# Whole-tile weight split: raw weight tiles typed float32r with the low part written back in place, the separate low pool removed, and the raw and hi pools resized

A Trainium2 kernel in Tile, reviewed for correctness before it was run.

## The reference

~~~python
import math
import jax, jax.numpy as jnp
from jax import lax
import numpy as np
D_MODEL = 2048
BATCH = 1
SEQ = 256
DEPTH = 1
CHUNK = 64
Q_BLOCK = 128
CONV_WIDTH = D_MODEL // 2
ATTN_WIDTH = D_MODEL - CONV_WIDTH
CONV_KERNEL = 31
N_HEADS = 8
V_HEAD_DIM = ATTN_WIDTH // N_HEADS
QK_HEAD_DIM = V_HEAD_DIM // 2
D_FF = 5632
N_MOD = 9
IN_WIDTH = 2 * CONV_WIDTH + 3 * ATTN_WIDTH
EPS = 1e-6
NEG_INF = -1e30
kernel_name = 'hybrid_conformer_diffattn_macaron_block'
def rms_norm(x, g):
    xf = x.astype(jnp.float32)
    y = xf * lax.rsqrt(jnp.mean(xf * xf, axis=-1, keepdims=True) + EPS)
    return (y * g.astype(jnp.float32)).astype(x.dtype)
def layer_norm(x, g, b):
    xf = x.astype(jnp.float32)
    mu = jnp.mean(xf, axis=-1, keepdims=True)
    xc = xf - mu
    y = xc * lax.rsqrt(jnp.mean(xc * xc, axis=-1, keepdims=True) + EPS)
    return (y * g.astype(jnp.float32) + b.astype(jnp.float32)).astype(x.dtype)
def modulate(h, shift, scale):
    return h * (1 + scale) + shift
def swiglu(h, w_gate, w_up, w_down):
    return (jax.nn.silu(h @ w_gate) * (h @ w_up)) @ w_down
def alibi_slopes():
    return 2.0 ** (-8.0 * (jnp.arange(N_HEADS, dtype=jnp.float32) + 1.0) / N_HEADS)
def lambda_init_fn(layer_idx):
    return 0.8 - 0.6 * math.exp(-0.3 * layer_idx)
def conformer_conv(u, b_in, w_dw, b_dw, ln_g, ln_b):
    u = u + b_in
    a, g = jnp.split(u, 2, axis=-1)
    v = a * jax.nn.sigmoid(g)
    v = lax.conv_general_dilated(
        v, w_dw[:, None, :], window_strides=(1,),
        padding=[(CONV_KERNEL - 1, 0)],
        dimension_numbers=('NWC', 'WIO', 'NWC'),
        feature_group_count=CONV_WIDTH) + b_dw
    return jax.nn.silu(layer_norm(v, ln_g, ln_b))
def diff_attention(q, k, v, lam, subln_g, lam_init):
    B, S = q.shape[0], q.shape[1]
    n_blk = S // Q_BLOCK
    scale = QK_HEAD_DIM ** -0.5
    slopes = alibi_slopes()
    k_pos = jnp.arange(S)
    k_chunk = k_pos // CHUNK
    q_blocks = q.reshape(B, n_blk, Q_BLOCK, N_HEADS, 2, QK_HEAD_DIM).transpose(1, 0, 2, 3, 4, 5)
    def block(args):
        q_blk, i = args
        q_pos = i * Q_BLOCK + jnp.arange(Q_BLOCK)
        s = jnp.einsum('bqhmd,bkhmd->bhmqk', q_blk, k).astype(jnp.float32) * scale
        dist = jnp.abs(q_pos[:, None] - k_pos[None, :]).astype(jnp.float32)
        allowed = k_chunk[None, :] <= (q_pos // CHUNK)[:, None]
        s = jnp.where(allowed, s - slopes[None, :, None, None, None] * dist, NEG_INF)
        p = jax.nn.softmax(s, axis=-1)
        a = p[:, :, 0] - lam * p[:, :, 1]
        return jnp.einsum('bhqk,bkhe->bqhe', a.astype(v.dtype), v)
    o = lax.map(block, (q_blocks, jnp.arange(n_blk)))
    o = o.transpose(1, 0, 2, 3, 4).reshape(B, S, N_HEADS, V_HEAD_DIM)
    o = rms_norm(o, subln_g) * (1.0 - lam_init)
    return o.reshape(B, S, ATTN_WIDTH)
def setup_inputs(seed: int = 0) -> dict:
    key = jax.random.key(seed)
    ks = jax.random.split(key, 26)
    f32 = jnp.float32
    D, L = D_MODEL, DEPTH
    def nrm(k, shape, std):
        return jax.random.normal(k, shape, f32) * std
    return {
        'x': nrm(ks[0], (BATCH, SEQ, D), 1.0),
        'c': nrm(ks[1], (BATCH, D), 1.0),
        'w_ada': nrm(ks[2], (L, D, N_MOD * D), 0.5 * D ** -0.5),
        'b_ada': nrm(ks[3], (L, N_MOD * D), 0.01),
        'g_pre': 1.0 + nrm(ks[4], (L, 3, D), 0.02),
        'g_post': 1.0 + nrm(ks[5], (L, 3, D), 0.02),
        'w_ffn1_gate': nrm(ks[6], (L, D, D_FF), D ** -0.5),
        'w_ffn1_up': nrm(ks[7], (L, D, D_FF), D ** -0.5),
        'w_ffn1_down': nrm(ks[8], (L, D_FF, D), D_FF ** -0.5),
        'w_in': nrm(ks[9], (L, D, IN_WIDTH), D ** -0.5),
        'b_in_conv': nrm(ks[10], (L, 2 * CONV_WIDTH), 0.02),
        'w_dw': nrm(ks[11], (L, CONV_KERNEL, CONV_WIDTH), CONV_KERNEL ** -0.5),
        'b_dw': nrm(ks[12], (L, CONV_WIDTH), 0.02),
        'conv_ln_g': 1.0 + nrm(ks[13], (L, CONV_WIDTH), 0.02),
        'conv_ln_b': nrm(ks[14], (L, CONV_WIDTH), 0.02),
        'lam_q1': nrm(ks[15], (L, QK_HEAD_DIM), 0.1),
        'lam_k1': nrm(ks[16], (L, QK_HEAD_DIM), 0.1),
        'lam_q2': nrm(ks[17], (L, QK_HEAD_DIM), 0.1),
        'lam_k2': nrm(ks[18], (L, QK_HEAD_DIM), 0.1),
        'subln_g': 1.0 + nrm(ks[19], (L, V_HEAD_DIM), 0.02),
        'w_out': nrm(ks[20], (L, CONV_WIDTH + ATTN_WIDTH, D), (CONV_WIDTH + ATTN_WIDTH) ** -0.5),
        'w_ffn2_gate': nrm(ks[21], (L, D, D_FF), D ** -0.5),
        'w_ffn2_up': nrm(ks[22], (L, D, D_FF), D ** -0.5),
        'w_ffn2_down': nrm(ks[23], (L, D_FF, D), D_FF ** -0.5),
    }
def reference(x, c, w_ada, b_ada, g_pre, g_post, w_ffn1_gate, w_ffn1_up, w_ffn1_down,
              w_in, b_in_conv, w_dw, b_dw, conv_ln_g, conv_ln_b,
              lam_q1, lam_k1, lam_q2, lam_k2, subln_g, w_out,
              w_ffn2_gate, w_ffn2_up, w_ffn2_down):
    B, S = x.shape[0], x.shape[1]
    split_pts = [2 * CONV_WIDTH, 2 * CONV_WIDTH + ATTN_WIDTH, 2 * CONV_WIDTH + 2 * ATTN_WIDTH]
    for l in range(DEPTH):
        lam_init = lambda_init_fn(l)
        mod = (jax.nn.silu(c) @ w_ada[l] + b_ada[l])[:, None, :]
        sh1, sc1, gt1, sh2, sc2, gt2, sh3, sc3, gt3 = jnp.split(mod, N_MOD, axis=-1)
        h = modulate(rms_norm(x, g_pre[l, 0]), sh1, sc1)
        x = x + 0.5 * gt1 * rms_norm(swiglu(h, w_ffn1_gate[l], w_ffn1_up[l], w_ffn1_down[l]), g_post[l, 0])
        h = modulate(rms_norm(x, g_pre[l, 1]), sh2, sc2)
        proj = h @ w_in[l]
        u_conv, q, k, v = jnp.split(proj, split_pts, axis=-1)
        y_conv = conformer_conv(u_conv, b_in_conv[l], w_dw[l], b_dw[l], conv_ln_g[l], conv_ln_b[l])
        q = q.reshape(B, S, N_HEADS, 2, QK_HEAD_DIM)
        k = k.reshape(B, S, N_HEADS, 2, QK_HEAD_DIM)
        v = v.reshape(B, S, N_HEADS, V_HEAD_DIM)
        lam = (jnp.exp(jnp.sum(lam_q1[l].astype(jnp.float32) * lam_k1[l].astype(jnp.float32)))
               - jnp.exp(jnp.sum(lam_q2[l].astype(jnp.float32) * lam_k2[l].astype(jnp.float32)))
               + lam_init)
        y_attn = diff_attention(q, k, v, lam, subln_g[l], lam_init)
        y_mix = jnp.concatenate([y_conv, y_attn], axis=-1) @ w_out[l]
        x = x + gt2 * rms_norm(y_mix, g_post[l, 1])
        h = modulate(rms_norm(x, g_pre[l, 2]), sh3, sc3)
        x = x + 0.5 * gt3 * rms_norm(swiglu(h, w_ffn2_gate[l], w_ffn2_up[l], w_ffn2_down[l]), g_post[l, 2])
    return x
_drawn_inputs = setup_inputs
def setup_inputs(seed=0):
    import zlib
    import numpy as np
    out = dict(_drawn_inputs(seed))
    spreads = {}
    factors = {'b_ada': 3.969,
     'g_pre': 6.218,
     'g_post': 7.78,
     'b_in_conv': 22.445,
     'b_dw': 8.0,
     'conv_ln_g': 36.788,
     'conv_ln_b': 37.711,
     'lam_q1': 4.996,
     'lam_k1': 6.773,
     'lam_q2': 5.318,
     'lam_k2': 8.0,
     'subln_g': 34.344}
    for name, (base, spread) in spreads.items():
        noise = np.random.default_rng([zlib.crc32(name.encode()), seed]).standard_normal(out[name].shape)
        drawn = base * np.exp(spread * noise) if base else spread * noise
        out[name] = __import__('jax').numpy.asarray(drawn.astype(out[name].dtype))
    for name, factor in factors.items():
        out[name] = (out[name] * factor).astype(out[name].dtype)
    return out
~~~

## The kernel before

This version passed the check below.

~~~python
import math
from contextlib import ExitStack
import concourse.bass as bass
import concourse.tile as tile
from concourse import mybir
from concourse.masks import make_identity
from concourse._compat import with_exitstack
F32 = mybir.dt.float32
F32R = mybir.dt.float32r
AF = mybir.ActivationFunctionType
ALU = mybir.AluOpType
AX = mybir.AxisListType
PSUM = bass.MemoryType.PSUM
P = 128
D = 2048
S = 256
NT = S // P
NK = D // P
DFF = 5632
NFF = DFF // P
CW = 1024
NC_ = CW // P
KW = 31
NH = 8
DH = 64
EPS = 1e-6
NEG = -1e30
LAM_INIT = 0.8 - 0.6 * math.exp(-0.3 * 0)
SCALE = DH ** -0.5
NMOD = 9
C_C = 0
C_BADA = C_C + NK
C_GPRE = C_BADA + NMOD * NK
C_GPOST = C_GPRE + 3 * NK
C_BIN = C_GPOST + 3 * NK
C_WDW = C_BIN + 2 * NC_
C_BDW = C_WDW + NC_ * KW
C_LNG = C_BDW + NC_
C_LNB = C_LNG + NC_
C_SUB = C_LNB + NC_
C_END = C_SUB + 1
FF_GROUPS = [(0, 12), (12, 24), (24, 36), (36, 44)]
NF = (24, 2, 6)
HM, HC, HV = 4, 3, 2
SET = (6, 2, 6)
CUTS = (4, 8, 12, NK)
EVERY1 = 1.25
TAPS = (3, 3, 3, 3)
MIXC = 2
LATE = 1.4
LEAD = 2
FLIP = 1
LASTC = 3
N_LAST = 2
ANCH = 0
RAW = 5
HI = 4
TMP = 4
BIG = 46
@with_exitstack
def block_kernel(ctx: ExitStack, tc: tile.TileContext, x, cols, lamv, wada,
                 wk1, wgu1, wd1, wkc, wqk, wv, wo, wk2, wgu2, wd2, out):
    nc = tc.nc
    pool = lambda name, bufs, **k: ctx.enter_context(tc.tile_pool(name=name, bufs=bufs, **k))
    cp = pool("const", 1)
    rawp = pool("raw", RAW)
    hip = pool("hi", HI)
    lop = pool("lo", HI)
    bp = pool("big", BIG)
    tp = pool("tmp", TMP)
    sp = pool("small", 4)
    ps = pool("ps", 8, space=PSUM)
    n_name = [0]
    def nm(s):
        n_name[0] += 1
        return f"{s}_{n_name[0]}"
    def bank():
        return ps.tile([P, 512], F32, tag="ps", name=nm("ps"))
    def big(dt=F32):
        return bp.tile([P, 512], dt, tag="big", name=nm("big"))
    def tmp(dt=F32):
        return tp.tile([P, 512], dt, tag="tmp", name=nm("tmp"))
    def small(n, tag):
        return sp.tile([P, n], F32, tag=tag, name=nm(tag))
    par = cp.tile([P, C_END], F32, tag="par", name="par")
    nc.sync.dma_start(par, cols)
    xt = [cp.tile([P, D], F32, tag=f"x{t}", name=f"x{t}") for t in range(NT)]
    for u in range(2):
        for t in range(NT):
            cs = slice(u * 1024, (u + 1) * 1024)
            nc.sync.dma_start(xt[t][:, cs], x[t * P:(t + 1) * P, cs])
    ident = cp.tile([P, P], F32, tag="ident", name="ident")
    make_identity(nc, ident)
    csil = cp.tile([P, NK], F32, tag="csil", name="csil")
    nc.scalar.activation(csil, par[:, C_C:C_C + NK], AF.Silu)
    for m in (1, 4, 7):
        c0 = C_BADA + m * NK
        nc.vector.tensor_scalar(out=par[:, c0:c0 + NK], in0=par[:, c0:c0 + NK], scalar1=1.0, scalar2=None,
                                op0=ALU.add)
    crow = cp.tile([P, D], F32, tag="crow", name="crow")
    gs = cp.tile([P, 3 * NK], F32, tag="gs", name="gs")
    sh = cp.tile([P, 3 * NK], F32, tag="sh", name="sh")
    gt = cp.tile([P, 3 * NK], F32, tag="gt", name="gt")
    def rows_of(col4):
        b = bank()
        for j in range(4):
            nc.tensor.transpose(b[:, j * P:(j + 1) * P], col4[:, j:j + 1].broadcast_to([P, P]), ident)
        return b
    last_dve = [None]
    def behind_dve(f, *a):
        with tc.issue_after(last_dve[0].ins):
            return f(*a)
    begin = tc.manual_schedule(engines={mybir.EngineType.DVE, mybir.EngineType.Activation})
    begin.__enter__()
    for u in range(4):
        last_dve[0] = nc.vector.tensor_copy(crow[:, u * 512:(u + 1) * 512], rows_of(csil[:, u * 4:(u + 1) * 4]))
    fill = []
    n_fill = [0]
    def load(src, w=2048):
        raw = rawp.tile([P, 2048], F32, tag="raw", name=nm("raw"))
        nc.sync.dma_start(raw[:, :w], src)
        return raw
    def split(raw, half, w=1024):
        r = raw[:, half * w:(half + 1) * w]
        hi = hip.tile([P, 1024], F32R, tag="hi", name=nm("hi"))
        nc.scalar.copy(hi[:, :w], r)
        lo = lop.tile([P, 1024], F32R, tag="lo", name=nm("lo"))
        ins = nc.vector.tensor_tensor(out=lo[:, :w], in0=r, in1=hi[:, :w].bitcast(F32), op=ALU.subtract)
        if fill:
            with tc.issue_after(ins.ins):
                for f in fill[:n_fill[0]]:
                    f()
            del fill[:n_fill[0]]
        return hi, lo
    def split_act(v, w=512):
        hi = big(F32R)
        nc.scalar.copy(hi[:, :w], v[:, :w])
        lo = big(F32R)
        nc.vector.tensor_tensor(out=lo[:, :w], in0=v[:, :w], in1=hi[:, :w].bitcast(F32),
                                op=ALU.subtract)
        return hi, lo
    def ada_chunk(m, kt):
        raw = load(wada[m * NK + kt])
        acc = small(1, "acc")
        nc.vector.scalar_tensor_tensor(out=raw, in0=raw, scalar=1.0, in1=crow, op0=ALU.mult, op1=ALU.mult,
                                       accum_out=acc)
        l, kind = divmod(m, 3)
        c0 = l * NK + kt
        bias = par[:, C_BADA + m * NK + kt:C_BADA + m * NK + kt + 1]
        if kind == 0:
            nc.vector.tensor_tensor(out=sh[:, c0:c0 + 1], in0=acc, in1=bias, op=ALU.add)
        else:
            dst, g = (gs, C_GPRE) if kind == 1 else (gt, C_GPOST)
            nc.vector.scalar_tensor_tensor(out=dst[:, c0:c0 + 1], in0=acc, scalar=bias,
                                           in1=par[:, g + c0:g + c0 + 1], op0=ALU.add, op1=ALU.mult)
    def rsqrt_of(ss, n, width, mul):
        red = small(width, f"rs{width}")
        nc.vector.reduce_sum(red, ss, axis=AX.X)
        return rsqrt_tail(red, n, width, mul)
    def rsqrt_tail(red, n, width, mul):
        k = 1.0 / (mul * mul)
        nc.vector.tensor_scalar(out=red, in0=red, scalar1=k / n, scalar2=k * EPS,
                                op0=ALU.mult, op1=ALU.add)
        sq = small(width, f"sq{width}")
        nc.scalar.activation(sq, red, AF.Sqrt)
        r = small(width, f"ri{width}")
        nc.vector.reciprocal(r, sq)
        return r
    def pre_norm(l, xn, h, kt):
        b = bank()
        for t in range(NT):
            src = xn[t][kt // 4]
            o = (kt % 4) * P
            nc.tensor.transpose(b[:, t * P:(t + 1) * P], src[:, o:o + P], ident)
        v = tmp()
        c = l * NK + kt
        if l and kt % 2 == 0:
            nc.vector.tensor_scalar(out=v[:, :S], in0=b[:, :S], scalar1=gs[:, c:c + 1],
                                    scalar2=sh[:, c:c + 1], op0=ALU.mult, op1=ALU.add)
        else:
            nc.scalar.activation(v[:, :S], b[:, :S], AF.Identity, bias=sh[:, c:c + 1], scale=gs[:, c:c + 1])
        both = big(F32R)
        nc.scalar.copy(both[:, :S], v[:, :S])
        last_dve[0] = nc.vector.tensor_tensor(out=both[:, S:], in0=v[:, :S], in1=both[:, :S].bitcast(F32),
                                              op=ALU.subtract)
        h.append(both)
    cols512 = lambda a, u: a[:, u * 512:(u + 1) * 512]
    def sum_sq(a, out_):
        j = tmp()
        nc.scalar.activation(j, a, AF.Square, accum_out=out_)
    def normed(t, ss):
        r = rsqrt_of(ss, D, 1, 1.0)
        row = []
        for u in range(4):
            b = big()
            if u % 2:
                nc.scalar.activation(b, cols512(xt[t], u), AF.Copy, scale=r)
            else:
                i = nc.vector.tensor_scalar(out=b, in0=cols512(xt[t], u), scalar1=r, scalar2=None, op0=ALU.mult)
                if u == 0:
                    last_dve[0] = i
            row.append(b)
        return row
    def close(t, y, ss, mul, final):
        ry = rsqrt_of(ss[t], D, 1, mul)
        ssx = small(4, f"ssx{t}")
        for u in range(4):
            xs = cols512(xt[t], u)
            o = tmp() if final else xs
            nc.vector.scalar_tensor_tensor(out=o, in0=y[t][u], scalar=ry, in1=xs, op0=ALU.mult, op1=ALU.add)
            if final:
                nc.sync.dma_start(out[t * P:(t + 1) * P, u * 512:(u + 1) * 512], o)
            else:
                sum_sq(xs, ssx[:, u:u + 1])
        return None if final else normed(t, ssx)
    last_mm = [None]
    def mm3(o, a, b, first, last):
        (ah, al), (bh, bl) = a, b
        nc.tensor.matmul(o, ah, bh, start=first, stop=False)
        nc.tensor.matmul(o, ah, bl, start=False, stop=False)
        last_mm[0] = nc.tensor.matmul(o, al, bh, start=False, stop=last)
    def behind(f, *a):
        with tc.issue_after(last_mm[0].ins):
            f(*a)
    def s_tile(src, h):
        raw = load(src)
        b = bank()
        for half in range(2):
            wh, wl = split(raw, half)
            for k8 in range(8):
                kt = half * 8 + k8
                ws = slice(k8 * P, (k8 + 1) * P)
                mm3(b[:, :S], (wh[:, ws], wl[:, ws]), (h[kt][:, :S], h[kt][:, S:]), kt == 0, kt == NK - 1)
        return b
    class Front:
        def __init__(self, w, h, n, behind=None):
            self.w, self.h, self.n, self.behind = w, h, n, behind
            self.per = 2048 // (2 * n * P)
            self.sum = None
        def step(self, kt, first, last):
            n, per = self.n, self.per
            if first:
                self.banks = [bank() for _ in range(n)]
            if kt % per == 0:
                self.raw = load(self.w[kt // per], per * 2 * n * P)
            hh, hl = self.h[kt][:, :S], self.h[kt][:, S:]
            w = max(n * P, 1024) if per > 1 else n * P
            for half in range(2):
                o = (kt % per) * 2 * n * P + half * n * P
                if o % w == 0:
                    if self.behind is not None and kt < ANCH:
                        with tc.issue_after(self.behind.ins):
                            self.wh, self.wl = split(self.raw, o // w, w)
                    else:
                        self.wh, self.wl = split(self.raw, o // w, w)
                for j in range(n):
                    ws = slice(o % w + j * P, o % w + (j + 1) * P)
                    b = self.banks[j][:, half * S:(half + 1) * S]
                    nc.tensor.matmul(b, self.wh[:, ws], hh, start=first and half == 0, stop=False)
                    nc.tensor.matmul(b, self.wh[:, ws], hl, start=False, stop=False)
                    last_mm[0] = nc.tensor.matmul(b, self.wl[:, ws], hh, start=False,
                                                  stop=last and half == 1)
        def spill(self):
            if self.sum is None:
                self.sum = [big() for _ in range(self.n)]
                for a, b in zip(self.sum, self.banks):
                    nc.scalar.copy(a, b)
            else:
                for a, b in zip(self.sum, self.banks):
                    nc.vector.tensor_tensor(out=a, in0=b, in1=a, op=ALU.add)
        def tiles(self, j):
            b = (self.sum or self.banks)[j]
            return b[:, :S], b[:, S:]
    class MFront:
        def __init__(self, w, h, n):
            self.w, self.h, self.n = w, h, n
            self.sum = None
        def step(self, kt, first, last):
            n = self.n
            if first:
                self.banks = [[bank() for _ in range(NT)] for _ in range(n)]
            for j in range(n):
                i = kt * n + j
                if i % 4 == 0:
                    self.raw = load(self.w[i // 4])
                if i % 2 == 0:
                    self.parts = halves(self.raw, i % 4 // 2)
                for t in range(NT):
                    m_product(self.banks[j][t], t, (self.h[kt][:, :S], self.h[kt][:, S:]), self.parts[i % 2],
                              first, last)
        def spill(self):
            if self.sum is None:
                self.sum = [[big() for _ in range(NT)] for _ in range(self.n)]
                for a, b in zip(self.sum, self.banks):
                    for t in range(NT):
                        nc.scalar.copy(a[t], b[t])
            else:
                for a, b in zip(self.sum, self.banks):
                    for t in range(NT):
                        nc.vector.tensor_tensor(out=a[t], in0=b[t], in1=a[t], op=ALU.add)
        def block(self, j):
            return (self.sum or self.banks)[j]
    def halves(raw, half):
        w = split(raw, half)
        return [tuple(p[:, j * 512:(j + 1) * 512] for p in w) for j in range(2)]
    def m_product(b, t, act, w, first, last):
        ah, al = act
        cs = slice(t * P, (t + 1) * P)
        mm3(b, (ah[:, cs], al[:, cs]), w, first, last)
    def m_unit(srcs, acts, hooks={}, last=True, banks=None, tick=lambda: None):
        first = banks is None
        banks = banks or [bank() for _ in range(NT)]
        n = 4 * len(srcs)
        for ci, s in enumerate(srcs):
            raw = load(s)
            for half in range(2):
                if 2 * ci + half in hooks:
                    hooks[2 * ci + half]()
                elif 2 * ci + half >= FLIP:
                    pop()
                for j, w in enumerate(halves(raw, half)):
                    k = ci * 4 + half * 2 + j
                    for t in range(NT):
                        m_product(banks[t], t, acts[k], w, first and k == 0, last and k == n - 1)
            tick()
        return banks
    def glu(b):
        v = tmp()
        for t in range(NT):
            o = slice(t * S, (t + 1) * S)
            nc.scalar.activation(v[:, o], b[t][:, :S], AF.Silu)
            nc.vector.tensor_tensor(out=v[:, o], in0=b[t][:, S:], in1=v[:, o], op=ALU.mult)
        return v
    left = []
    def pop():
        if left:
            left.pop(0)()
    def to_acts(v, acts):
        b = bank()
        for j in range(2):
            for t in range(NT):
                nc.tensor.transpose(b[:, j * S + t * P:j * S + (t + 1) * P],
                                    v[:, t * S + j * P:t * S + (j + 1) * P], ident)
        mh, ml = split_act(b)
        acts.extend([(mh[:, o:o + S], ml[:, o:o + S]) for o in (0, S)])
    def m_last(units, acts, after):
        ws, first = {}, {}
        banks = {}
        for i, (u, srcs, open_) in enumerate(units):
            first[u] = open_ is None
            banks[u] = open_ or [bank() for _ in range(NT)]
            ws[u] = []
            for s in srcs:
                raw = load(s)
                for half in range(2):
                    if i == len(units) - 1:
                        ws[u] += halves(raw, half)
                    else:
                        ws[u] += [split_act(raw[:, c:c + 512]) for c in (half * 1024, half * 1024 + 512)]
        for t in range(NT):
            for u, _, _ in units:
                n = len(ws[u])
                for k in range(n):
                    m_product(banks[u][t], t, acts[k], ws[u][k], first[u] and k == 0, k == n - 1)
                after(u, t, banks[u][t])
    def gate_row(l, u):
        return rows_of(gt[:, l * NK + 4 * u:l * NK + 4 * (u + 1)])
    def leave(blocks, acts):
        vs = []
        for i in range(len(blocks) + 1):
            def f(i=i):
                if i:
                    behind(to_acts, vs[i - 1], acts)
                if i < len(blocks):
                    vs.append(glu(blocks[i]))
            left.append(f)
    def ffn(l, h, front, facts, wgu, wd, bg, every, final):
        y = [[None] * 4 for _ in range(NT)]
        ss = [small(4, f"ssy{t}") for t in range(NT)]
        n = [0]
        def tick():
            n[0] += 1
            while n[0] >= every:
                n[0] -= every
                next(bg, None)
        xn = []
        hacts = [(a[:, :S], a[:, S:]) for a in h]
        nfb = NF[l] // 2
        for gi, (f0, f1) in enumerate(FF_GROUPS):
            end = gi == len(FF_GROUPS) - 1
            acts = facts[gi] if gi in facts else []
            for p in range(f0 // 2, f1 // 2):
                if p >= nfb:
                    v = glu(m_unit([wgu[kq, p] for kq in range(4)], hacts, tick=tick))
                    left.append(lambda v=v, acts=acts: behind(to_acts, v, acts))
                elif front:
                    v = glu(front.block(p))
                    left.append(lambda v=v, acts=acts: behind(to_acts, v, acts))
            gb = {}
            if end:
                need([(3 * l + 2, kt) for kt in range(NK)], bg)
            def evac(u, t, b):
                if gi == 0:
                    y[t][u] = big()
                    nc.scalar.copy(y[t][u], b)
                    return
                nc.vector.tensor_tensor(out=y[t][u], in0=b, in1=y[t][u], op=ALU.add)
                if end:
                    sum_sq(y[t][u], ss[t][:, u:u + 1])
                    nc.vector.tensor_tensor(out=y[t][u], in0=y[t][u], in1=gb[u], op=ALU.mult)
                if end and u == 3:
                    xn.append(close(t, y, ss, 0.5, final))
            srcs = lambda u: [wd[c, u] for c in range(f0 // 4, f1 // 4)]
            for u in range(4 - N_LAST if end else 4):
                if end:
                    gb[u] = gate_row(l, u)
                banks = m_unit(srcs(u), acts, tick=tick)
                for t in range(NT):
                    evac(u, t, banks[t])
            if end:
                for u in range(4 - N_LAST, 4):
                    gb[u] = gate_row(l, u)
                m_last([(u, srcs(u), None) for u in range(4 - N_LAST, 4)], acts, evac)
        return xn
    done = set()
    def ada_of(pairs):
        for m, kt in pairs:
            ada_chunk(m, kt)
            done.add((m, kt))
            yield
    def need(pairs, gen):
        while not all(pr in done for pr in pairs):
            next(gen)
    def first_front(xn, wk, late, bg):
        h = []
        front = [MFront(w, h, SET[0] // 2) for w in wk]
        def channels(kt):
            if kt == 0:
                behind_dve(next, late)
            else:
                next(late)
            next(late)
            pre_norm(0, xn, h, kt)
        facts = {}
        for c, (k0, k1) in enumerate(zip((0,) + CUTS, CUTS)):
            steps = [(f, kt) for f in front for kt in range(k0, k1)]
            coming = range(k1, CUTS[c + 1]) if k1 < NK else range(0)
            ahead = len(range(k0, k1)) if c == 0 else 0
            n = len(steps) - ahead
            for i, (f, kt) in enumerate(steps):
                if i < ahead:
                    channels(kt)
                j = i - ahead
                if j >= 0:
                    for k in coming[j * len(coming) // n:(j + 1) * len(coming) // n]:
                        channels(k)
                    if not coming and j % LASTC == LASTC - 1:
                        next(bg)
                f.step(kt, kt == k0, kt == k1 - 1)
                if kt == k1 - 1:
                    f.spill()
                    if k1 == NK:
                        g = front.index(f) * SET[0] // FF_GROUPS[0][1]
                        leave([f.block(j) for j in range(f.n)], facts.setdefault(g, []))
                elif k1 == NK:
                    pop()
        return h, facts
    def front_of(l, xn, wk, late):
        h = []
        front = Front(wk, h, SET[l], last_dve[0]) if l == 1 else MFront(wk, h, SET[l] // 2)
        n_late = 0
        for i in range(NK + LEAD):
            if i < NK:
                need([(3 * l, i), (3 * l + 1, i)], late)
                pre_norm(l, xn, h, i)
            n_late += 1
            while n_late >= LATE:
                n_late -= LATE
                behind_dve(next, late, None)
            if i >= LEAD:
                front.step(i - LEAD, i == LEAD, i == NK + LEAD - 1)
        return h, front
    xn = []
    ssx = [small(4, f"ssx{t}") for t in range(NT)]
    def squares(u):
        cs = slice(u * 1024, (u + 1) * 1024)
        nc.vector.scalar_tensor_tensor(out=hip.tile([P, 1024], F32, tag="hi", name=nm("sq")), in0=xt[1][:, cs],
                                       scalar=1.0, in1=xt[1][:, cs], op0=ALU.mult, op1=ALU.mult,
                                       accum_out=ssx[1][:, u:u + 1])
        for v in range(2):
            sum_sq(cols512(xt[0], 2 * u + v), ssx[0][:, 2 * u + v:2 * u + v + 1])
    for u in range(2):
        squares(u)
    xn = [normed(0, ssx[0]), normed(1, ssx[1][:, 0:2])]
    begin.__exit__(None, None, None)
    bg = ada_of([(m, kt) for m in (2, 3, 4, 5) for kt in range(NK)] + [(m, kt) for kt in range(NK) for m in (6, 7)])
    h, facts = first_front(xn, wk1, ada_of([(m, kt) for kt in range(NK) for m in (1, 0)]), bg)
    xn = ffn(0, h, None, facts, wgu1, wd1, bg, EVERY1, False)
    lv = cp.tile([P, 4, DH], F32, tag="lv", name="lv")
    nc.sync.dma_start(lv.rearrange("p a b -> p (a b)"), lamv.partition_broadcast(P))
    onesc = cp.tile([P, P], F32, tag="onesc", name="onesc")
    nc.gpsimd.memset(onesc, 1.0 / CW)
    dist = cp.tile([P, 3 * P], F32, tag="dist", name="dist")
    nc.gpsimd.iota(dist[:, 0:P], pattern=[[-1, P]], base=0, channel_multiplier=1,
                   allow_small_or_imprecise_dtypes=True)
    nc.gpsimd.iota(dist[:, P:3 * P], pattern=[[-1, 2 * P]], base=P, channel_multiplier=1,
                   allow_small_or_imprecise_dtypes=True)
    nc.scalar.activation(dist, dist, AF.Abs)
    nlam = cp.tile([P, 1], F32, tag="nlam", name="nlam")
    lprod = cp.tile([P, 2, DH], F32, tag="lprod", name="lprod")
    lred = cp.tile([P, 2], F32, tag="lred", name="lred")
    nc.vector.tensor_tensor(out=lprod, in0=lv[:, 0::2, :], in1=lv[:, 1::2, :], op=ALU.mult)
    nc.vector.reduce_sum(lred, lprod, axis=AX.X)
    nc.scalar.activation(lred, lred, AF.Exp)
    nc.vector.tensor_tensor(out=nlam, in0=lred[:, 1:2], in1=lred[:, 0:1], op=ALU.subtract)
    nc.vector.tensor_scalar(out=nlam, in0=nlam, scalar1=-LAM_INIT, scalar2=None, op0=ALU.add)
    h = []
    need([(m, kt) for m in (3, 4) for kt in range(NK)], bg)
    h, front = front_of(1, xn, wkc[0], iter(()))
    co = [big() for _ in range(NC_ // 2)]
    cot = lambda c: co[c // 2][:, (c % 2) * S:(c % 2 + 1) * S]
    vps = []
    def tap(c, j):
        w = par[:, C_WDW + c * KW + j:C_WDW + c * KW + j + 1]
        if j == 0:
            nc.vector.tensor_scalar(out=cot(c), in0=vps[c][:, 0:S], scalar1=w,
                                    scalar2=par[:, C_BDW + c:C_BDW + c + 1], op0=ALU.mult, op1=ALU.add)
        else:
            nc.vector.scalar_tensor_tensor(out=cot(c), in0=vps[c][:, j:j + S], scalar=w, in1=cot(c),
                                           op0=ALU.mult, op1=ALU.add)
    n_fill[0] = TAPS[0]
    for c in range(NC_):
        if c < NF[1]:
            ba, bgg = front.tiles(c)
        else:
            ba = s_tile(wqk[c - NF[1]], h)
            bgg = s_tile(wqk[NC_ - 2 * NF[1] + c], h)
        sg = tmp()
        nc.scalar.activation(sg[:, :S], bgg[:, :S], AF.Sigmoid,
                             bias=par[:, C_BIN + NC_ + c:C_BIN + NC_ + c + 1])
        vp = big()[:, :S + KW - 1]
        nc.gpsimd.memset(vp[:, 0:KW - 1], 0.0)
        nc.vector.scalar_tensor_tensor(out=vp[:, KW - 1:], in0=ba[:, :S],
                                       scalar=par[:, C_BIN + c:C_BIN + c + 1], in1=sg[:, :S],
                                       op0=ALU.add, op1=ALU.mult)
        vps.append(vp)
        if c % 2:
            fill += [lambda c=c_, j=j: tap(c, j) for j in range(KW) for c_ in (c - 1, c)]
    w_q, w_k = wqk[2 * (NC_ - NF[1]):], wqk[2 * (NC_ - NF[1]) + NH:]
    qk, prob, aTs = {}, {}, {}
    gsub = cp.tile([P, 1], F32, tag="gsub", name="gsub")
    nc.vector.tensor_scalar(out=gsub, in0=par[:, C_SUB:C_SUB + 1], scalar1=1.0 - LAM_INIT, scalar2=None,
                            op0=ALU.mult)
    den = cp.tile([P, NH * NT], F32, tag="den", name="den")
    def project(w, hd, i):
        if (hd // 2, i) not in qk:
            qk[hd // 2, i] = big()
        o = (hd % 2) * S
        nc.scalar.copy(qk[hd // 2, i][:, o:o + S], s_tile(w[hd], h)[:, :S])
    def softmax(hd):
        q2, k2 = qk[hd // 2, 0], qk[hd // 2, 1]
        o = (hd % 2) * S
        slope = 2.0 ** (-8.0 * (hd + 1.0) / NH)
        qts = ((0, 0, P), (1, P, 3 * P))
        p = []
        for m in range(2):
            pr = slice(m * DH, (m + 1) * DH)
            b = bank()
            for qt, c0, c1 in qts:
                nc.tensor.matmul(b[:, c0:c1], q2[pr, o + qt * P:o + (qt + 1) * P], k2[pr, o:o + c1 - c0],
                                 start=True, stop=True)
            pm = big()
            nc.vector.scalar_tensor_tensor(out=pm[:, :3 * P], in0=dist, scalar=-slope / SCALE,
                                           in1=b[:, :3 * P], op0=ALU.mult, op1=ALU.add)
            for qt, c0, c1 in qts:
                nc.gpsimd.memset(pm[0:64, c1 - 64:c1], NEG)
            p.append(pm)
        mx = small(4, "mx")
        for m in range(2):
            for qt, c0, c1 in qts:
                nc.vector.reduce_max(mx[:, 2 * qt + m:2 * qt + m + 1], p[m][:, c0:c1], axis=AX.X)
        nc.vector.tensor_scalar(out=mx, in0=mx, scalar1=-SCALE, scalar2=None, op0=ALU.mult)
        d0 = den[:, hd * NT:(hd + 1) * NT]
        d1 = small(2, "sm")
        for m, d in ((0, d0), (1, d1)):
            for qt, c0, c1 in qts:
                nc.scalar.activation(p[m][:, c0:c1], p[m][:, c0:c1], AF.Exp,
                                     bias=mx[:, 2 * qt + m:2 * qt + m + 1], scale=SCALE,
                                     accum_out=d[:, qt:qt + 1])
        f = small(2, "sf")
        nc.vector.reciprocal(f, d1)
        nc.vector.scalar_tensor_tensor(out=f, in0=f, scalar=nlam, in1=d0, op0=ALU.mult, op1=ALU.mult)
        for qt, c0, c1 in qts:
            nc.vector.scalar_tensor_tensor(out=p[0][:, c0:c1], in0=p[1][:, c0:c1], scalar=f[:, qt:qt + 1],
                                           in1=p[0][:, c0:c1], op0=ALU.mult, op1=ALU.add)
        prob[hd] = p
    def flip(hd):
        b = bank()
        for n in range(3):
            nc.tensor.transpose(b[:, n * P:(n + 1) * P], prob[hd][0][:, n * P:(n + 1) * P], ident)
        aTs[hd] = prob[hd][1]
        nc.scalar.copy(aTs[hd][:, :3 * P], b[:, :3 * P])
    v = {}
    heads = {}
    acts = []
    def values(u, hooks):
        hacts = [(h[kt][:, :S], h[kt][:, S:]) for kt in range(NK)]
        banks = m_unit([wv[kq, u] for kq in range(4)], hacts, hooks)
        for t in range(NT):
            v[t, u] = big()
            nc.scalar.copy(v[t, u], banks[t])
    def mix_values(u):
        bs = []
        sq = small(8, "rs8")
        for hp in (0, 1):
            bo = bank()
            for j in range(2):
                e = 2 * hp + j
                a = aTs[4 * u + e]
                vs = lambda t: v[t, u][:, e * P:(e + 1) * P]
                nc.tensor.matmul(bo[:, j * S:j * S + P], a[:, 0:P], vs(0), start=True, stop=True)
                nc.tensor.matmul(bo[:, j * S + P:(j + 1) * S], a[:, P:2 * P], vs(0), start=True, stop=False)
                nc.tensor.matmul(bo[:, j * S + P:(j + 1) * S], a[:, 2 * P:3 * P], vs(1), start=False, stop=True)
            o = tmp()
            nc.scalar.activation(o, bo, AF.Square)
            nc.vector.reduce_sum(sq[:, 4 * hp:4 * hp + 4], o.rearrange("p (a b) -> p a b", b=P), axis=AX.X)
            bs.append(bo)
        rd = small(8, "rd8")
        nc.vector.reciprocal(rd, den[:, 8 * u:8 * (u + 1)])
        nc.vector.tensor_tensor(out=sq, in0=sq, in1=rd, op=ALU.mult)
        nc.vector.tensor_tensor(out=sq, in0=sq, in1=rd, op=ALU.mult)
        r = rsqrt_tail(sq, P, 8, 1.0)
        nc.vector.tensor_tensor(out=r, in0=r, in1=rd, op=ALU.mult)
        for hp in (0, 1):
            on = tmp()
            nc.vector.tensor_tensor(
                out=on.rearrange("p (a b) -> p a b", b=P), in0=bs[hp].rearrange("p (a b) -> p a b", b=P),
                in1=r[:, 4 * hp:4 * hp + 4].rearrange("p (a b) -> p a b", b=1).broadcast_to([P, 4, P]),
                op=ALU.mult)
            heads[u, hp] = on
    def head_acts(u):
        for hp in (0, 1):
            b = bank()
            for n in range(4):
                nc.tensor.transpose(b[:, n * P:(n + 1) * P], heads[u, hp][:, n * P:(n + 1) * P], ident)
            ya = tmp()
            nc.scalar.activation(ya, b, AF.Copy, scale=gsub)
            yh, yl = split_act(ya)
            acts.extend([(yh[:, o:o + S], yl[:, o:o + S]) for o in (0, S)])
    for hd in range(NH):
        project(w_q, hd, 0)
        if hd >= 1:
            behind(softmax, hd - 1)
        if hd >= 2:
            behind(flip, hd - 2)
        project(w_k, hd, 1)
    n_fill[0] = TAPS[1]
    values(0, {2: lambda: behind(softmax, NH - 1), 4: lambda: behind(flip, NH - 2)})
    n_fill[0] = TAPS[2]
    values(1, {0: lambda: behind(flip, NH - 1), HM: lambda: behind(mix_values, 0)})
    behind(head_acts, 0)
    behind(mix_values, 1)
    def mean_of(acc):
        b = bank()
        nc.tensor.matmul(b[:, :S], onesc, acc[:, 0:S], start=True, stop=False)
        nc.tensor.matmul(b[:, :S], onesc, acc[:, S:2 * S], start=False, stop=True)
        return b
    def center():
        acc = tmp()
        nc.vector.tensor_tensor(out=acc, in0=co[0], in1=co[1], op=ALU.add)
        for t_ in co[2:]:
            nc.vector.tensor_tensor(out=acc, in0=acc, in1=t_, op=ALU.add)
        mu = mean_of(acc)
        for t_ in co:
            for j in range(2):
                nc.vector.tensor_tensor(out=t_[:, j * S:(j + 1) * S], in0=t_[:, j * S:(j + 1) * S],
                                        in1=mu[:, :S], op=ALU.subtract)
    conv_acts = []
    def normalize():
        acc = tmp()
        for i, t_ in enumerate(co):
            if i == 0:
                nc.scalar.activation(acc, t_, AF.Square)
            else:
                q = tmp()
                nc.scalar.activation(q, t_, AF.Square)
                nc.vector.tensor_tensor(out=acc, in0=acc, in1=q, op=ALU.add)
        vb = mean_of(acc)
        rln = tmp()
        nc.vector.tensor_scalar(out=rln[:, :S], in0=vb[:, :S], scalar1=EPS, scalar2=None, op0=ALU.add)
        nc.scalar.activation(rln[:, S:2 * S], rln[:, :S], AF.Sqrt)
        nc.vector.reciprocal(rln[:, :S], rln[:, S:2 * S])
        for i, t_ in enumerate(co):
            for j in range(2):
                c = 2 * i + j
                e = t_[:, j * S:(j + 1) * S]
                nc.vector.scalar_tensor_tensor(out=e, in0=e, scalar=par[:, C_LNG + c:C_LNG + c + 1],
                                               in1=rln[:, :S], op0=ALU.mult, op1=ALU.mult)
                nc.scalar.activation(e, e, AF.Silu, bias=par[:, C_LNB + c:C_LNB + c + 1])
            yh, yl = split_act(t_)
            conv_acts.extend([(yh[:, o:o + S], yl[:, o:o + S]) for o in (0, S)])
    y = [[None] * 4 for _ in range(NT)]
    ss = [small(4, f"ssy{t}") for t in range(NT)]
    of_heads = lambda u: [wo[2 + kq, u] for kq in range(2)]
    of_conv = lambda u: [wo[kq, u] for kq in range(2)]
    n_fill[0] = TAPS[3]
    open_ = [m_unit(of_heads(0), acts, {2: lambda: behind(head_acts, 1)}, last=False)]
    def conv_done():
        for f in fill:
            f()
        fill.clear()
        behind(center)
    open_.append(m_unit(of_heads(1), acts, {HC: conv_done}, last=False))
    open_.append(m_unit(of_heads(2), acts, {HV: lambda: behind(normalize)}, last=False))
    need([(5, kt) for kt in range(NK)], bg)
    xn = []
    gb = {}
    def mix_evac(u, t, b):
        sum_sq(b, ss[t][:, u:u + 1])
        y[t][u] = big()
        nc.vector.tensor_tensor(out=y[t][u], in0=b, in1=gb[u], op=ALU.mult)
        if u == 3:
            xn.append(close(t, y, ss, 1.0, False))
    for u in range(4):
        gb[u] = tmp()
        nc.scalar.copy(gb[u], gate_row(1, u))
        if u == 3:
            open_.append(m_unit(of_heads(u), acts, last=False))
        for _ in range(MIXC):
            next(bg, None)
        if u < 4 - N_LAST:
            m_unit(of_conv(u), conv_acts, banks=open_[u])
            for t in range(NT):
                mix_evac(u, t, open_[u][t])
    m_last([(u, of_conv(u), open_[u]) for u in range(4 - N_LAST, 4)], conv_acts, mix_evac)
    h, front = front_of(2, xn, wk2[0], bg)
    ffn(2, h, front, {}, wgu2, wd2, ada_of([(8, kt) for kt in range(NK)]), 6, True)
def _layout(i):
    import numpy as np
    c = np.ascontiguousarray
    col = lambda a: a.reshape(-1, P).T
    w_ada = i["w_ada"][0]
    b_ada = i["b_ada"][0]
    wdw = i["w_dw"][0].reshape(KW, NC_, P).transpose(2, 1, 0).reshape(P, NC_ * KW)
    cols = np.concatenate(
        [col(i["c"][0]), col(b_ada), col(i["g_pre"][0]), col(i["g_post"][0]), col(i["b_in_conv"][0]), wdw,
         col(i["b_dw"][0]), col(i["conv_ln_g"][0]), col(i["conv_ln_b"][0]), col(i["subln_g"][0])], axis=1)
    lamv = np.concatenate([i["lam_q1"][0], i["lam_k1"][0], i["lam_q2"][0], i["lam_k2"][0]])
    s_blocks = lambda w: c(w.reshape(NK, P, -1, P).transpose(2, 1, 0, 3)).reshape(-1, P, 2048)
    m_blocks = lambda w: c(w.reshape(-1, 4, P, w.shape[1] // 512, 512).transpose(0, 3, 2, 1, 4)).reshape(
        -1, w.shape[1] // 512, P, 2048)
    def front(l, a, b):
        n = SET[l]
        per = 2048 // (2 * n * P)
        sets = []
        for f in range(0, NF[l] * P, n * P):
            w = np.concatenate([a[:, f:f + n * P], b[:, f:f + n * P]], axis=1)
            sets.append(w.reshape(NK // per, per, P, 2 * n * P).transpose(0, 2, 1, 3).reshape(NK // per, P, -1))
        return c(np.stack(sets))
    def m_front(l, w):
        n = SET[l] // 2
        w = w.reshape(NK, P, -1, n, 512).transpose(2, 0, 3, 1, 4)[:NF[l] // SET[l]]
        return c(w.reshape(NF[l] // SET[l], NK * n // 4, 4, P, 512).transpose(0, 1, 3, 2, 4)).reshape(
            NF[l] // SET[l], -1, P, 2048)
    w_in = i["w_in"][0]
    pairs = lambda a, b: np.concatenate([a.reshape(D, -1, S), b.reshape(D, -1, S)], axis=2).reshape(D, -1)
    gu1 = pairs(i["w_ffn1_gate"][0], i["w_ffn1_up"][0])
    gu2 = pairs(i["w_ffn2_gate"][0], i["w_ffn2_up"][0])
    return {
        "x": c(i["x"][0]),
        "cols": c(cols),
        "lamv": c(lamv),
        "wada": c(w_ada.T).reshape(NMOD * NK, P, D),
        "wk1": m_front(0, gu1[:, :NF[0] * S]),
        "wgu1": m_blocks(gu1),
        "wd1": m_blocks(i["w_ffn1_down"][0]),
        "wkc": front(1, w_in[:, :CW], w_in[:, CW:2 * CW]),
        "wqk": s_blocks(np.concatenate([w_in[:, NF[1] * P:CW], w_in[:, CW + NF[1] * P:4 * CW]], axis=1)),
        "wv": m_blocks(w_in[:, 4 * CW:]),
        "wo": m_blocks(i["w_out"][0]),
        "wk2": m_front(2, gu2[:, :NF[2] * S]),
        "wgu2": m_blocks(gu2),
        "wd2": m_blocks(i["w_ffn2_down"][0]),
    }
def kernel(**inputs):
    import numpy as np
    import concourse.bacc as bacc
    from concourse.bass_utils import run_bass_kernel_spmd
    nc = bacc.Bacc("TRN2", target_bir_lowering=False, num_devices=1)
    arrays, args = {}, []
    for name, a in _layout({k: np.asarray(v) for k, v in inputs.items()}).items():
        arrays[f"in_{name}"] = a
        args.append(nc.dram_tensor(f"in_{name}", a.shape, mybir.dt.from_np(a.dtype), kind="ExternalInput").ap())
    args.append(nc.dram_tensor("out_0", (S, D), F32, kind="ExternalOutput").ap())
    with tile.TileContext(nc) as tc:
        block_kernel(tc, *args)
    r = run_bass_kernel_spmd(nc, [arrays], core_ids=[0])
    return r.results[0]["out_0"].reshape(1, S, D)
~~~

## The change

Each 128x2048 weight block is now split into high and low float32r parts in one pass instead of two halves. One ScalarE copy makes the high part, and one VectorE subtract writes the low part back over the loaded tile, so the `lo` pool disappears. The freed space buys a sixth raw buffer and full-width `hi` tiles, and the number of ScalarE and VectorE instructions on weights halves. The unused `ANCH` path is removed, and the convolution taps keep their rate with `2 * n_fill[0]` per split.

~~~diff
--- before.py
+++ after.py
@@ -51,11 +51,10 @@
 LEAD = 2
 FLIP = 1
 LASTC = 3
 N_LAST = 2
-ANCH = 0
-RAW = 5
-HI = 4
+RAW = 6
+HI = 3
 TMP = 4
 BIG = 46
 @with_exitstack
 def block_kernel(ctx: ExitStack, tc: tile.TileContext, x, cols, lamv, wada,
@@ -64,9 +63,8 @@
     pool = lambda name, bufs, **k: ctx.enter_context(tc.tile_pool(name=name, bufs=bufs, **k))
     cp = pool("const", 1)
     rawp = pool("raw", RAW)
     hip = pool("hi", HI)
-    lop = pool("lo", HI)
     bp = pool("big", BIG)
     tp = pool("tmp", TMP)
     sp = pool("small", 4)
     ps = pool("ps", 8, space=PSUM)
@@ -115,24 +113,23 @@
     for u in range(4):
         last_dve[0] = nc.vector.tensor_copy(crow[:, u * 512:(u + 1) * 512], rows_of(csil[:, u * 4:(u + 1) * 4]))
     fill = []
     n_fill = [0]
-    def load(src, w=2048):
-        raw = rawp.tile([P, 2048], F32, tag="raw", name=nm("raw"))
-        nc.sync.dma_start(raw[:, :w], src)
+    def load(src, dt=F32):
+        raw = rawp.tile([P, 2048], dt, tag="raw", name=nm("raw"))
+        nc.sync.dma_start(raw, src if dt == F32 else src.bitcast(dt))
         return raw
-    def split(raw, half, w=1024):
-        r = raw[:, half * w:(half + 1) * w]
-        hi = hip.tile([P, 1024], F32R, tag="hi", name=nm("hi"))
-        nc.scalar.copy(hi[:, :w], r)
-        lo = lop.tile([P, 1024], F32R, tag="lo", name=nm("lo"))
-        ins = nc.vector.tensor_tensor(out=lo[:, :w], in0=r, in1=hi[:, :w].bitcast(F32), op=ALU.subtract)
+    def parts(src):
+        raw = load(src, F32R)
+        hi = hip.tile([P, 2048], F32R, tag="hi", name=nm("hi"))
+        nc.scalar.copy(hi, raw.bitcast(F32))
+        ins = nc.vector.tensor_tensor(out=raw, in0=raw.bitcast(F32), in1=hi.bitcast(F32), op=ALU.subtract)
         if fill:
             with tc.issue_after(ins.ins):
-                for f in fill[:n_fill[0]]:
+                for f in fill[:2 * n_fill[0]]:
                     f()
-            del fill[:n_fill[0]]
-        return hi, lo
+            del fill[:2 * n_fill[0]]
+        return hi, raw
     def split_act(v, w=512):
         hi = big(F32R)
         nc.scalar.copy(hi[:, :w], v[:, :w])
         lo = big(F32R)
@@ -222,40 +219,30 @@
     def behind(f, *a):
         with tc.issue_after(last_mm[0].ins):
             f(*a)
     def s_tile(src, h):
-        raw = load(src)
         b = bank()
-        for half in range(2):
-            wh, wl = split(raw, half)
-            for k8 in range(8):
-                kt = half * 8 + k8
-                ws = slice(k8 * P, (k8 + 1) * P)
-                mm3(b[:, :S], (wh[:, ws], wl[:, ws]), (h[kt][:, :S], h[kt][:, S:]), kt == 0, kt == NK - 1)
+        wh, wl = parts(src)
+        for kt in range(NK):
+            ws = slice(kt * P, (kt + 1) * P)
+            mm3(b[:, :S], (wh[:, ws], wl[:, ws]), (h[kt][:, :S], h[kt][:, S:]), kt == 0, kt == NK - 1)
         return b
     class Front:
-        def __init__(self, w, h, n, behind=None):
-            self.w, self.h, self.n, self.behind = w, h, n, behind
+        def __init__(self, w, h, n):
+            self.w, self.h, self.n = w, h, n
             self.per = 2048 // (2 * n * P)
             self.sum = None
         def step(self, kt, first, last):
             n, per = self.n, self.per
             if first:
                 self.banks = [bank() for _ in range(n)]
             if kt % per == 0:
-                self.raw = load(self.w[kt // per], per * 2 * n * P)
+                self.wh, self.wl = parts(self.w[kt // per])
             hh, hl = self.h[kt][:, :S], self.h[kt][:, S:]
-            w = max(n * P, 1024) if per > 1 else n * P
             for half in range(2):
                 o = (kt % per) * 2 * n * P + half * n * P
-                if o % w == 0:
-                    if self.behind is not None and kt < ANCH:
-                        with tc.issue_after(self.behind.ins):
-                            self.wh, self.wl = split(self.raw, o // w, w)
-                    else:
-                        self.wh, self.wl = split(self.raw, o // w, w)
                 for j in range(n):
-                    ws = slice(o % w + j * P, o % w + (j + 1) * P)
+                    ws = slice(o + j * P, o + (j + 1) * P)
                     b = self.banks[j][:, half * S:(half + 1) * S]
                     nc.tensor.matmul(b, self.wh[:, ws], hh, start=first and half == 0, stop=False)
                     nc.tensor.matmul(b, self.wh[:, ws], hl, start=False, stop=False)
                     last_mm[0] = nc.tensor.matmul(b, self.wl[:, ws], hh, start=False,
@@ -281,13 +268,11 @@
                 self.banks = [[bank() for _ in range(NT)] for _ in range(n)]
             for j in range(n):
                 i = kt * n + j
                 if i % 4 == 0:
-                    self.raw = load(self.w[i // 4])
-                if i % 2 == 0:
-                    self.parts = halves(self.raw, i % 4 // 2)
+                    self.parts = quarters(self.w[i // 4])
                 for t in range(NT):
-                    m_product(self.banks[j][t], t, (self.h[kt][:, :S], self.h[kt][:, S:]), self.parts[i % 2],
+                    m_product(self.banks[j][t], t, (self.h[kt][:, :S], self.h[kt][:, S:]), self.parts[i % 4],
                               first, last)
         def spill(self):
             if self.sum is None:
                 self.sum = [[big() for _ in range(NT)] for _ in range(self.n)]
@@ -299,11 +284,11 @@
                     for t in range(NT):
                         nc.vector.tensor_tensor(out=a[t], in0=b[t], in1=a[t], op=ALU.add)
         def block(self, j):
             return (self.sum or self.banks)[j]
-    def halves(raw, half):
-        w = split(raw, half)
-        return [tuple(p[:, j * 512:(j + 1) * 512] for p in w) for j in range(2)]
+    def quarters(src):
+        w = parts(src)
+        return [tuple(p[:, j * 512:(j + 1) * 512] for p in w) for j in range(4)]
     def m_product(b, t, act, w, first, last):
         ah, al = act
         cs = slice(t * P, (t + 1) * P)
         mm3(b, (ah[:, cs], al[:, cs]), w, first, last)
@@ -311,18 +296,18 @@
         first = banks is None
         banks = banks or [bank() for _ in range(NT)]
         n = 4 * len(srcs)
         for ci, s in enumerate(srcs):
-            raw = load(s)
+            ws = quarters(s)
             for half in range(2):
                 if 2 * ci + half in hooks:
                     hooks[2 * ci + half]()
                 elif 2 * ci + half >= FLIP:
                     pop()
-                for j, w in enumerate(halves(raw, half)):
+                for j in range(2):
                     k = ci * 4 + half * 2 + j
                     for t in range(NT):
-                        m_product(banks[t], t, acts[k], w, first and k == 0, last and k == n - 1)
+                        m_product(banks[t], t, acts[k], ws[k % 4], first and k == 0, last and k == n - 1)
             tick()
         return banks
     def glu(b):
         v = tmp()
@@ -350,14 +335,13 @@
             first[u] = open_ is None
             banks[u] = open_ or [bank() for _ in range(NT)]
             ws[u] = []
             for s in srcs:
-                raw = load(s)
-                for half in range(2):
-                    if i == len(units) - 1:
-                        ws[u] += halves(raw, half)
-                    else:
-                        ws[u] += [split_act(raw[:, c:c + 512]) for c in (half * 1024, half * 1024 + 512)]
+                if i == len(units) - 1:
+                    ws[u] += quarters(s)
+                else:
+                    raw = load(s)
+                    ws[u] += [split_act(raw[:, c:c + 512]) for c in range(0, 2048, 512)]
         for t in range(NT):
             for u, _, _ in units:
                 n = len(ws[u])
                 for k in range(n):
@@ -466,9 +450,9 @@
                     pop()
         return h, facts
     def front_of(l, xn, wk, late):
         h = []
-        front = Front(wk, h, SET[l], last_dve[0]) if l == 1 else MFront(wk, h, SET[l] // 2)
+        front = Front(wk, h, SET[l]) if l == 1 else MFront(wk, h, SET[l] // 2)
         n_late = 0
         for i in range(NK + LEAD):
             if i < NK:
                 need([(3 * l, i), (3 * l + 1, i)], late)
@@ -483,9 +467,9 @@
     xn = []
     ssx = [small(4, f"ssx{t}") for t in range(NT)]
     def squares(u):
         cs = slice(u * 1024, (u + 1) * 1024)
-        nc.vector.scalar_tensor_tensor(out=hip.tile([P, 1024], F32, tag="hi", name=nm("sq")), in0=xt[1][:, cs],
+        nc.vector.scalar_tensor_tensor(out=hip.tile([P, 2048], F32, tag="hi", name=nm("sq"))[:, :1024], in0=xt[1][:, cs],
                                        scalar=1.0, in1=xt[1][:, cs], op0=ALU.mult, op1=ALU.mult,
                                        accum_out=ssx[1][:, u:u + 1])
         for v in range(2):
             sum_sq(cols512(xt[0], 2 * u + v), ssx[0][:, 2 * u + v:2 * u + v + 1])
~~~

## The check

The check is the build for the chip, then a run in the instruction-level simulator with its race detector on. The run must end, and the outputs must be finite and agree with the reference within bounds. The ways it can end:

A. it passes
B. a data race: two accesses to the same memory (SBUF, PSUM or DRAM) that nothing orders, a PSUM bank conflict among them
C. a semaphore race: a wait that different increments can meet, or an increment or clear that is not ordered with a wait and can change what the wait sees
D. deadlock or hang: instructions wait on each other for ever, whether the build finds the cycle, the simulator stops, or the run times out
E. NaN or inf turns up in an output or on the way
F. wrong values: finite, but they differ from the reference by more than the check allows
G. a read of memory that was never written or still holds another tile's data, or an access out of bounds
H. the build refuses the kernel: no space, an operand or instruction that the hardware rules do not allow, or a check of the builder such as low-precision accumulation
I. the chip stops the program with an error

## The review, before the run

**DMA into the float32r tile (least trusted).** Before the change every load used an F32 tile: `rawp.tile([P, 2048], F32, ...)` filled by `nc.sync.dma_start(raw[:, :w], src)`. Now `parts` calls `load(src, F32R)`. That issues `nc.sync.dma_start(raw, src if dt == F32 else src.bitcast(dt))` with a float32r destination and a DRAM source bitcast to float32r.

The bitcast looks as if it makes the two dtypes equal. The Trainium skill's page "DMA: Bandwidth & Descriptors" says otherwise. A float32r source is read as float32, so a float32r destination always counts as a cast. Casting during a DMA belongs to the GpSimd (SWDGE) path only, and that split is enforced at build time.

`nc.sync` is the HWDGE path, so this transfer is a cast on a queue that may not cast. It is reached at the first `MFront.step`, through `quarters(self.w[i // 4])`. All front, gate/up, value and `s_tile` weights use it too. The old code never had a float32r DMA destination: all F32R tiles were written by ScalarE or VectorE. An F32 tile, viewed as float32r for the subtract's output and the matmul, would avoid this DMA rule.

**SBUF space.** Before: raw 5 x 8 KiB, hi 4 x 4 KiB, lo 4 x 4 KiB, which is 72 KiB per partition. After: raw 6 x 8 KiB and hi 3 x 8 KiB, also 72 KiB. Safe.

**In-place subtract.** ScalarE reads `raw.bitcast(F32)` into `hi`. VectorE then reads raw and hi and writes raw. Tile's tracking orders the ScalarE read before the overwrite, and the matmuls on `wl` after it. `tensor_tensor` has no 2-port mode, and output and input addresses match exactly, so the elementwise overwrite is sound.

**Slot reuse and deadlock.** A raw slot is now held until the last matmul on the low part.
- `MFront` with n = 3 keeps a load across two `kt` steps. In that gap `channels` needs raws for two ada chunks. One held plus two fits six.
- Each chunk of `first_front` covers 4 x 3 = 12 blocks per front, exactly three loads, so no parts cross a chunk boundary.
- `m_last` holds two raws and two hi tiles for its last unit, because `srcs` has two entries both for groups 36–44 and for `of_conv`. That is within 6 and 3.
- The other unit's raws are freed after `split_act`.
- No release waits for more later slots than are free.

**Indices.**
- `Front` with n = 2 has `per` = 4, and `o = (kt % per) * 512 + half * 256` gives the same columns as the old half offset plus remainder.
- `m_unit` uses `ws[k % 4]`, which equals `half * 2 + j`.
- `MFront` uses `parts[i % 4]`, refreshed at `i % 4 == 0`.
- `s_tile` walks 16 slices of 128.

All match the layouts, and every load fills the full 2048 columns, so no unwritten bytes are read.

**`squares`.** It takes a 2048-wide `hi` tile but writes only `[:, :1024]` and never reads it back. Safe.

**Taps.** Each split now covers 2048 columns and pops `2 * n_fill[0]` taps, the old rate. `conv_done` flushes the rest before `center`.

**Hooks and ordering.** In `m_unit` the split is traced before hooks and `pop()`, while acts are still appended before the matmuls that use them. `behind` still points at the preceding matmul.

**PSUM and numerics.** Bank counts, start and stop flags, and the three products are unchanged. The high part is rounded by the same ScalarE copy and the low part by the same subtract. Values would agree with the old version if the program built and the DMA left the low bits of the weights in place.

Every other suspicion closes. What remains open is the float32r DMA from the sync queue, which the documented build rule forbids.

Chances: A 21%, B 1%, C 1%, D 3%, E 0.5%, F 1.5%, G 1%, H 70%, I 1%.

Forecast: H.

## The result

The version was refused by the build.

~~~text
ValueError: only gpsimd can initiate dmas that cast (dtypes that differ, or float32r to float32r), but attempted to cast in_=AP(tensor=DRamTensorHandle(name='in_wk1', shape=VecI64([4, 12, 128, 2048]), dtype=dt.float32r, base_partition=0, manual_sbuf_range=None, manual_base_name=None, donated_from=None), offset=0, ap=[[2048, 128], [1, 2048]], const_val=None, runtime_checks=(), dep_tracking_offset=None) to out=AP(tensor=Tile(name='raw_40_193', shape=VecI64([128, 2048]), dtype=dt.float32r, base_partition=0, manual_sbuf_range=None, manual_base_name=None, donated_from=None), offset=0, ap=[[2048, 128], [1, 2048]], const_val=None, runtime_checks=(), dep_tracking_offset=None)
  line 272, in step: self.parts = quarters(self.w[i // 4])
  line 289, in quarters: w = parts(src)
  line 122, in parts: raw = load(src, F32R)
  line 119, in load: nc.sync.dma_start(raw, src if dt == F32 else src.bitcast(dt))
~~~

## The repair

A later version passed the same check. Against the failing version:

~~~diff
--- before.py
+++ after.py
@@ -52,10 +52,10 @@
 FLIP = 1
 LASTC = 3
 N_LAST = 2
-RAW = 6
+RAW = 4
 HI = 3
 TMP = 4
-BIG = 46
+BIG = 43
 @with_exitstack
 def block_kernel(ctx: ExitStack, tc: tile.TileContext, x, cols, lamv, wada,
                  wk1, wgu1, wd1, wkc, wqk, wv, wo, wk2, wgu2, wd2, out):
@@ -64,6 +64,7 @@
     cp = pool("const", 1)
     rawp = pool("raw", RAW)
     hip = pool("hi", HI)
+    lop = pool("lo", HI)
     bp = pool("big", BIG)
     tp = pool("tmp", TMP)
     sp = pool("small", 4)
@@ -114,21 +115,22 @@
         last_dve[0] = nc.vector.tensor_copy(crow[:, u * 512:(u + 1) * 512], rows_of(csil[:, u * 4:(u + 1) * 4]))
     fill = []
     n_fill = [0]
-    def load(src, dt=F32):
-        raw = rawp.tile([P, 2048], dt, tag="raw", name=nm("raw"))
-        nc.sync.dma_start(raw, src if dt == F32 else src.bitcast(dt))
+    def load(src):
+        raw = rawp.tile([P, 2048], F32, tag="raw", name=nm("raw"))
+        nc.sync.dma_start(raw, src)
         return raw
     def parts(src):
-        raw = load(src, F32R)
+        raw = load(src)
         hi = hip.tile([P, 2048], F32R, tag="hi", name=nm("hi"))
-        nc.scalar.copy(hi, raw.bitcast(F32))
-        ins = nc.vector.tensor_tensor(out=raw, in0=raw.bitcast(F32), in1=hi.bitcast(F32), op=ALU.subtract)
+        nc.scalar.copy(hi, raw)
+        lo = lop.tile([P, 2048], F32R, tag="lo", name=nm("lo"))
+        ins = nc.vector.tensor_tensor(out=lo, in0=raw, in1=hi.bitcast(F32), op=ALU.subtract)
         if fill:
             with tc.issue_after(ins.ins):
                 for f in fill[:2 * n_fill[0]]:
                     f()
             del fill[:2 * n_fill[0]]
-        return hi, raw
+        return hi, lo
     def split_act(v, w=512):
         hi = big(F32R)
         nc.scalar.copy(hi[:, :w], v[:, :w])
~~~

## Which parts matter

Each of these was run through the same check:

- only the part of the repair at lines 55 to 58 (from `RAW = 6`) of the failing version: was refused by the build, as before
- only the part of the repair at lines 67 to 67 (from `bp = pool("big", BIG)`) of the failing version: was refused by the build, as before
- only the part of the repair at lines 131 to 131 (from `return hi, raw`) of the failing version: was refused by the build, as before
- the repair without its part at lines 55 to 58 (from `RAW = 6`) of the failing version: was refused by the build ("ValueError: Not enough space for pool "big" with 92 kb per partition, max_allocated=0 in MemoryType.SB. There was 80.90625 kb per partition left /   Pool allocated at kernel.py:63 /   line 782, in kernel: block_kernel(tc, *args)")
- the repair without its part at lines 117 to 125 (from `def load(src, dt=F32):`) of the failing version: was refused by the build, as before
- the repair without its part at lines 131 to 131 (from `return hi, raw`) of the failing version: was refused by the build ("AssertionError: matmul: lhsT has dtype dt.float32r and rhs dt.float32; when either input is float32 or float32r both must have the same dtype (the compiler back end fails NEFF generation with NCC_IBIR034 "Mixing of 32-bit and non-32-bit Matmult inputs not supported"); tensor_copy one operand into a tile of the other's dtype /   line 445, in first_front: f.step(kt, kt == k0, kt == k1 - 1) /   line 276, in step: m_product(self.banks[j][t], t, (self.h[kt][:, :S], self.h[kt][:, S:]), self.parts[i % 4],")

## Why

**The fault.** `parts` asks for a float32r raw tile with `raw = load(src, F32R)`. `load` then issues `nc.sync.dma_start(raw, src if dt == F32 else src.bitcast(dt))`. The bitcast makes both ends of the transfer float32r, so the declared dtypes agree.

The builder still counts that as a cast. Its message names the case: "dtypes that differ, or float32r to float32r". A cast may be started only from gpsimd, and this DMA is started from `nc.sync`, so the build stops.

**Where it stops.** The ada chunks call `load` with the default F32, so their DMAs are not casts. The first float32r load comes in `MFront.step`. At `kt = 0`, `j = 0`, `i` is 0 and `i % 4 == 0`, so `self.parts = quarters(self.w[i // 4])` loads `self.w[0]`. The message shows `in_wk1` at offset 0, and the traceback runs through `step`, `quarters`, `parts` and `load`. `s_tile`, `Front` and `m_unit` reach the same DMA through `parts`.

The raw tile was typed float32r because the low part is written back over the loaded tile and then goes into matmuls beside float32r operands. One tile was to be both the landing place of a plain DMA and a float32r operand.

**The repair.** The part at lines 117 to 125 removes the fault. `load` goes back to an F32 tile filled from an F32 source, and the float32r low part goes to its own tile, written by VectorE. Without that part the build refuses as before. This cures the fault, since no casting DMA remains.

The other parts make that cure buildable:

- `return hi, lo` is needed because raw is now F32. Left at `return hi, raw`, the build refuses with float32r `lhsT` against float32 `rhs`. In `mm3` the second product, `ah` with `bl`, is the first to pair a float32r `lhsT` with raw.
- `lop` supplies the tile. Alone, it changes nothing.
- `RAW = 4` and `BIG = 43` pay for it. With `RAW = 6`, raw, hi and lo take 48 + 24 + 24 = 96 KiB. The run without the size changes reports 80.90625 kb left for a 92 kb `big` pool.

By arithmetic neither of these two drops is enough alone. `RAW = 4` gives 96.90625 kb. At `BIG = 46`, 4.90625 kb would remain for the 8 KiB `tmp` pool. At `BIG = 43`, 10.90625 kb remains. With `BIG = 43` but `RAW = 6`, 86 kb does not fit in 80.90625. Each size alone was not run.

The sizes have nothing to do with the original refusal, since applying them alone leaves it as it was.

**Not settled.** An F32 raw tile whose low part is written and read through a float32r view would keep the in-place scheme; it was not run, and nothing shows that the builder accepts it. Moving the DMA to gpsimd would meet the wording of the message; it was not run. If the cast rounds, it would discard the low bits the subtract is meant to recover; nothing shown says whether it does. The failing version never ran, so its in-place subtract, its slot use and its values are untested.

## On a chip

No program for the chip came out of this version, so nothing shown measures harm there. The Trainium skill's "DMA: Bandwidth & Descriptors" says that casting during a DMA needs the GpSimd path and that this is enforced at build time. It does not say what a sync-queue transfer of float32r would do if it were let through.

## The review in hindsight

The review named the fault, the line and the letter. The deciding step was not stopping at equal dtypes: "The bitcast looks as if it makes the two dtypes equal", followed by the rule that a float32r destination always casts and that casts belong to the GpSimd queue. It also placed the first hit correctly, at the first `MFront.step` through `quarters(self.w[i // 4])`.

A useful support was the comparison with the earlier version, where every F32R tile was written by ScalarE or VectorE and none by a DMA.

The claims on slots, in-place ordering and values were never tested, because the build stopped before any of them mattered. The suggested F32 tile viewed as float32r was stated as avoiding "this DMA rule", which is as far as the evidence goes. The passing version used a separate `lo` tile instead.

## What to carry to other kernels

When a tile's dtype changes to float32r, look at every DMA that fills it and at the queue that issues it. A float32r destination counts as a cast even from a float32r source, and only gpsimd may start a casting DMA, so a bitcast on the source does not help. Landing the data in an F32 tile and letting a compute engine write a separate float32r tile passed here. That extra tile has to be paid for in SBUF, so add up the pools again.
